# A change to a kernel

A Trainium2 kernel in Tile. Each change is traced through the code before it is run; then its result is given, and at the end why.

## The inputs

From the reference program:

~~~python
D_MODEL = 2048
BATCH = 1
SEQ = 256
DEPTH = 1
MEM_LEN = 256
CONV_CH = D_MODEL // 2
CONV_WIDTH = 31
DA_HEADS = 4
DA_HEAD_DIM = 128
DA_QK = DA_HEADS * 2 * DA_HEAD_DIM
DA_WIDTH = DA_HEADS * 2 * DA_HEAD_DIM
XA_HEADS = 4
XA_HEAD_DIM = D_MODEL // 8
XA_WIDTH = XA_HEADS * XA_HEAD_DIM
N_BRANCH = 3
D_FF = 4 * D_MODEL
ROPE_THETA = 10000.0
Q_BLOCK = 128
NORM_EPS = 1e-6
IN_SIZES = (2 * CONV_CH, DA_QK, DA_QK, DA_WIDTH, XA_WIDTH, N_BRANCH * D_MODEL)
D_IN = sum(IN_SIZES)
kernel_name = "hybrid_conformer_diffattn_memxattn_gated"
_first_inputs = setup_inputs
_narrow_inputs = setup_inputs
~~~

The reference program's inputs, by name, type and shape:

~~~text
x: float32 [1, 256, 2048]
mem: float32 [1, 256, 2048]
positions: int32 [1, 256]
g_mix: float32 [1, 2048]
w_in: float32 [1, 2048, 12288]
w_dw: float32 [1, 31, 1024]
b_dw: float32 [1, 1024]
g_conv_ln: float32 [1, 1024]
b_conv_ln: float32 [1, 1024]
w_conv_out: float32 [1, 1024, 2048]
lambda_q1: float32 [1, 128]
lambda_k1: float32 [1, 128]
lambda_q2: float32 [1, 128]
lambda_k2: float32 [1, 128]
g_subln: float32 [1, 256]
w_da_out: float32 [1, 1024, 2048]
g_mem: float32 [1, 2048]
w_mem_kv: float32 [1, 2048, 2048]
w_xa_out: float32 [1, 1024, 2048]
w_mix_out: float32 [1, 2048, 2048]
g_mlp: float32 [1, 2048]
w_up: float32 [1, 2048, 8192]
w_down: float32 [1, 8192, 2048]
g_final: float32 [2048]
~~~

## The kernel

This version passes the check below.

~~~python
from contextlib import ExitStack, nullcontext
import numpy as np
import concourse.bass as bass
import concourse.tile as tile
from concourse import mybir
from concourse.masks import make_identity
from concourse._compat import with_exitstack
F32 = mybir.dt.float32
F32R = mybir.dt.float32r
I32 = mybir.dt.int32
U32 = mybir.dt.uint32
AF = mybir.ActivationFunctionType
ALU = mybir.AluOpType
AX = mybir.AxisListType
PSUM = bass.MemoryType.PSUM
P = 128
D = 2048
S = 256
NT = S // P
CH = 1024
TAPS = 31
DH = 128
DFF = 8192
EPS = 1e-6
G = 512
KB = 2
CONV_RATE = 0.6
NORM_RATE = 1.0
WARM = 8
LAMBDA_INIT = 0.8 - 0.6
NEG = -3.0e38
TWO_PI = float(np.nextafter(np.float32(2 * np.pi), np.float32(0)))
def _turn_pieces(n):
    digits = "0.15915494309189533576888376337251436203445964574045644874766734405889679763"
    from fractions import Fraction
    rest = Fraction(digits)
    out = []
    for i in range(n):
        ulp = Fraction(1, 2 ** (14 + 12 * i))
        q = rest // ulp
        out.append(float(q * ulp))
        rest -= q * ulp
    return out
class Act:
    def __init__(self, pool, name, nkt):
        self.name = name
        self.nkt = nkt
        self.pool = pool
        self.hi_u = {}
        self.lo_u = {}
        self.tasks = [None] * nkt
    def _unit(self, d, part, kt):
        u = kt // 8
        if u not in d:
            d[u] = self.pool.tile([P, 8, S], F32R, tag="unit", name=f"{self.name}_{part}{u}")
        return d[u]
    def hi(self, kt, n=1):
        return self._unit(self.hi_u, "hi", kt)[:, kt % 8 : kt % 8 + n, :]
    def lo(self, kt, n=1):
        return self._unit(self.lo_u, "lo", kt)[:, kt % 8 : kt % 8 + n, :]
class Task:
    def __init__(self, gen, rate=1.0):
        self.gen = gen
        self.rate = rate
        self.credit = 0.0
        self.done = False
    def tick(self):
        self.credit += self.rate
        while self.credit > 0.999:
            self.credit -= 1.0
            self.step()
    def step(self):
        if not self.done:
            try:
                next(self.gen)
            except StopIteration:
                self.done = True
    def finish(self):
        while not self.done:
            self.step()
@with_exitstack
def decoder_layer_kernel(
    ctx: ExitStack,
    tc: tile.TileContext,
    x, mem, positions, g_mix, w_in, w_dw, b_dw, g_conv_ln, b_conv_ln, w_conv_out,
    lambda_q1, lambda_k1, lambda_q2, lambda_k2, g_subln, w_da_out,
    g_mem, w_mem_kv, w_xa_out, w_mix_out, g_mlp, w_up, w_down, g_final, inv_freq,
    out,
):
    nc = tc.nc
    x, mem, out = x[0], mem[0], out[0]
    w_in, w_conv_out, w_da_out, w_mem_kv = w_in[0], w_conv_out[0], w_da_out[0], w_mem_kv[0]
    w_xa_out, w_mix_out, w_up, w_down = w_xa_out[0], w_mix_out[0], w_up[0], w_down[0]
    const = ctx.enter_context(tc.tile_pool(name="const", bufs=1))
    units = ctx.enter_context(tc.tile_pool(name="units", bufs=13))
    wpool = ctx.enter_context(tc.tile_pool(name="wpool", bufs=3))
    work = ctx.enter_context(tc.tile_pool(name="work", bufs=2))
    psum = ctx.enter_context(tc.tile_pool(name="psum", bufs=2, space=PSUM))
    mark = [None]
    first_load = []
    lanes = {"t": [], "conv": [], "a0": [], "a1": []}
    def spawn(gen, lane="t", rate=1.0):
        t = Task(gen, rate)
        lanes[lane].append(t)
        return t
    def prune():
        for lane in lanes.values():
            lane[:] = [t for t in lane if not t.done]
    def side_step():
        for lane in lanes.values():
            if lane:
                lane[0].tick()
        prune()
    def later(ins, first):
        tc.add_manual_dep(
            ins.ins, first.ins.name,
            mybir.DependencyInfo(mybir.DependencyClass.NoSync, mybir.DependencyReason.DATA),
            reason="issue order",
        )
    def finish(*tasks):
        for t in tasks:
            if t is not None:
                t.finish()
    ident = const.tile([P, P], F32, name="ident")
    neg_half = const.tile([P, 8], F32, name="neg_half")
    ones = const.tile([P, P], F32, name="ones")
    with tc.high_priority():
        nc.vector.memset(neg_half, -0.5)
        nc.vector.memset(ones, 1.0 / CH)
        make_identity(nc, ident)
        pw = psum.tile([P, P], F32, tag="at", name="pw")
        for _ in range(WARM):
            nc.tensor.matmul(pw, ones, ones, start=True, stop=True)
        warm = const.tile([P, 1], F32, name="warm")
        nc.scalar.activation(warm, neg_half[:, 0:1], AF.Square)
    def transpose(dst, src):
        k = src.shape[0]
        nc.tensor.transpose(dst, src, ident[:k, :k])
    vecs = (("g_mix", g_mix), ("g_mem", g_mem), ("g_mlp", g_mlp), ("b_dw", b_dw),
            ("g_ln", g_conv_ln), ("b_ln", b_conv_ln), ("g_sub", g_subln))
    col = {}
    n_vec = 0
    for nm, ap in vecs:
        col[nm] = n_vec
        n_vec += ap.shape[1] // P
    vec = const.tile([P, n_vec], F32, name="vec")
    rows_a = const.tile([16, P], F32, name="rows_a")
    rows_b = const.tile([n_vec - 16, P], F32, name="rows_b")
    nc.scalar.dma_start(rows_a, g_mix.rearrange("o (c p) -> (o c) p", p=P))
    def columns(rows, c0):
        n = rows.shape[0]
        pv = psum.tile([P, 512], F32, tag="at", name="pv")
        transpose(pv[:, :n], rows)
        nc.vector.tensor_copy(vec[:, c0 : c0 + n], pv[:, :n])
    def vcol(nm, i):
        return vec[:, col[nm] + i : col[nm] + i + 1]
    def rsqrt_of(ss, n, dim, name):
        m = const.tile([P, n], F32, name=name + "_m")
        nc.vector.tensor_scalar(m, ss, 1.0 / dim, EPS, ALU.mult, ALU.add)
        rv = const.tile([P, n], F32, name=name)
        nc.gpsimd.tensor_tensor(rv, m, neg_half[:, :n], op=ALU.pow)
        return rv
    def both(f):
        seen = []
        def g(t, ps):
            seen.append(ps)
            if len(seen) == NT:
                f(seen)
        return g
    def by_tok(a):
        return [a[:, t, :] for t in range(NT)]
    def to_parts(src, dst, kt0, nkt, gname=None):
        for b in range(0, nkt, 2):
            ps = psum.tile([P, 2, S], F32, tag="tr", name="tr")
            for c in range(2):
                for t in range(NT):
                    transpose(ps[:, c, t * P : (t + 1) * P], src[t][:, (b + c) * P : (b + c + 1) * P])
            yield
            k = kt0 + b
            if gname is None:
                nc.scalar.copy(dst.hi(k, 2), ps)
                nc.vector.tensor_tensor(dst.lo(k, 2), ps, dst.hi(k, 2).bitcast(F32), op=ALU.subtract)
            else:
                for c in range(2):
                    g = vcol(gname, k + c)
                    nc.scalar.activation(dst.hi(k + c), ps[:, c : c + 1, :], AF.Copy, scale=g)
                for c in range(2):
                    g = vcol(gname, k + c)
                    nc.vector.scalar_tensor_tensor(
                        dst.lo(k + c), ps[:, c : c + 1, :], g, dst.hi(k + c).bitcast(F32), ALU.mult, ALU.subtract
                    )
            yield
    def block_transpose(src, dst):
        B = 32
        for q in range(P // B):
            for c in range(P // B):
                for t in range(NT):
                    nc.vector.transpose(
                        dst[c * B : (c + 1) * B, :, t * P + q * B : t * P + (q + 1) * B],
                        src[t].rearrange("p (j c k) -> p j c k", c=P // B, k=B)[q * B : (q + 1) * B, :, c, :],
                    )
            yield
    def block_transpose2(src, dst):
        B = 32
        out_v = dst.rearrange("p j (t s) -> p t j s", t=NT)
        in_v = src.rearrange("p t (j c k) -> p t j c k", c=P // B, k=B)
        for q in range(P // B):
            for c in range(P // B):
                nc.vector.transpose(
                    out_v[c * B : (c + 1) * B, :, :, q * B : (q + 1) * B], in_v[q * B : (q + 1) * B, :, :, c, :]
                )
            yield
    def to_parts_dve(src, dst, kt0, gname=None):
        st = work.tile([P, G // P, S], F32, tag="chunk", name="st", bufs=4)
        yield from (block_transpose if isinstance(src, list) else block_transpose2)(src, st)
        for b in range(0, G // P, 2):
            k = kt0 + b
            if gname is None:
                nc.scalar.copy(dst.hi(k, 2), st[:, b : b + 2, :])
                nc.vector.tensor_tensor(dst.lo(k, 2), st[:, b : b + 2, :], dst.hi(k, 2).bitcast(F32), op=ALU.subtract)
            else:
                for c in range(2):
                    nc.scalar.activation(
                        dst.hi(k + c), st[:, b + c : b + c + 1, :], AF.Copy, scale=vcol(gname, k + c)
                    )
                for c in range(2):
                    nc.vector.scalar_tensor_tensor(
                        dst.lo(k + c), st[:, b + c : b + c + 1, :], vcol(gname, k + c),
                        dst.hi(k + c).bitcast(F32), ALU.mult, ALU.subtract,
                    )
            yield
    def transpose_plain(src, dst, kt0, nkt):
        for b in range(0, nkt, 2):
            ps = psum.tile([P, 2, S], F32, tag="tr", name="tr")
            for c in range(2):
                for t in range(NT):
                    transpose(ps[:, c, t * P : (t + 1) * P], src[t][:, (b + c) * P : (b + c + 1) * P])
            yield
            nc.scalar.copy(dst[:, kt0 + b : kt0 + b + 2, :], ps)
            yield
    def group(w, r0, c0, act, evac, prep=None, split=0):
        nkt = act.nkt
        nkb = nkt // KB
        ps = [psum.tile([P, G], F32, tag="acc", name=f"acc{t}", bufs=4) for t in range(NT)]
        def products(t, kt, whi, wlo):
            hi, lo = act.hi(kt)[:, 0, :], act.lo(kt)[:, 0, :]
            tt = slice(t * P, (t + 1) * P)
            c = kt % KB
            nc.tensor.matmul(ps[t], hi[:, tt], whi[:, c, :], start=kt == 0, stop=False)
            nc.tensor.matmul(ps[t], hi[:, tt], wlo[:, c, :], start=False, stop=False)
            return nc.tensor.matmul(ps[t], lo[:, tt], whi[:, c, :], start=False, stop=kt == nkt - 1)
        held = []
        for kb in range(nkb):
            k = kb * KB
            if prep is not None:
                prep(k)
            raw = wpool.tile([P, KB, G], F32, tag="raw", name="raw", bufs=5)
            ld = nc.sync.dma_start(
                raw, w[r0 + k * P : r0 + (k + KB) * P, c0 : c0 + G].rearrange("(c p) n -> p c n", p=P)
            )
            if prep is not None and kb < 2:
                later(ld, first_load[kb])
            whi = wpool.tile([P, KB, G], F32R, tag="whi", name="whi", bufs=4)
            wlo = wpool.tile([P, KB, G], F32R, tag="wlo", name="wlo")
            with tc.high_priority():
                nc.scalar.copy(whi, raw)
                nc.vector.tensor_tensor(wlo, raw, whi.bitcast(F32), op=ALU.subtract)
            if kb >= nkb - split:
                held.append((k, whi, wlo))
                continue
            for c in range(KB):
                finish(act.tasks[k + c])
                for t in range(NT):
                    mark[0] = products(t, k + c, whi, wlo)
            side_step()
        for k, _, _ in held:
            finish(*act.tasks[k : k + KB])
        mm = None
        for t in range(NT):
            with tc.issue_after(mm.ins) if mm is not None else nullcontext():
                for k, whi, wlo in held:
                    for c in range(KB):
                        mm = products(t, k + c, whi, wlo)
            evac(t, ps[t])
    def chunk_squares(xin, ssum, c):
        junk = work.tile([P, G], F32, tag="t2k", name="junk", bufs=4)
        for t in range(NT):
            nc.scalar.activation(junk, xin[:, t, :], AF.Square, accum_out=ssum[:, t, c : c + 1])
        yield
    def load_chunk(src, c, cuts):
        xin = work.tile([P, NT, G], F32, tag="chunk", name="xin", bufs=4)
        n = G // cuts
        for i in range(cuts):
            cols = slice(c * G + i * n, c * G + (i + 1) * n)
            first_load.append(
                nc.sync.dma_start(xin[:, :, i * n : (i + 1) * n], src[:, cols].rearrange("(t p) n -> p t n", p=P))
            )
        return xin
    def sum_rsqrt(ssum, dim, name):
        tot = const.tile([P, NT], F32, name=name + "_t")
        nc.vector.tensor_reduce(tot, ssum, AX.X, ALU.add)
        return rsqrt_of(tot, NT, dim, name)
    xT = Act(units, "xT", 16)
    ss_x = const.tile([P, NT, 4], F32, name="ss_x")
    rinv = {}
    x_parts = {}
    x_squares = []
    def x_prep(k):
        c = k // 4
        if k % 4 == 0:
            xin = load_chunk(x, c, 2 if c == 0 else 1)
            if c == 0:
                columns(rows_a, 0)
            x_parts[c] = Task(to_parts(by_tok(xin), xT, c * 4, 4, "g_mix"))
            x_squares.append(spawn(chunk_squares(xin, ss_x, c)))
        for _ in range(2):
            x_parts[c].step()
    cosT = const.tile([P, NT, DH // 2], F32, name="cosT")
    sinT = const.tile([P, NT, DH // 2], F32, name="sinT")
    taps = const.tile([P, TAPS * 8], F32, name="taps")
    lam = const.tile([P, 1], F32, name="lam")
    gsub = const.tile([P, 2], F32, name="gsub")
    def load_vectors():
        for nm, ap in vecs[1:]:
            r = col[nm] - 16
            nc.sync.dma_start(rows_b[r : r + ap.shape[1] // P, :], ap.rearrange("o (c p) -> (o c) p", p=P))
            yield
        yield
        columns(rows_b, 16)
        yield
    def load_taps():
        pw = psum.tile([P, 512], F32, tag="at", name="pw")
        for h in range(2):
            transpose(pw[:, h * 124 : (h + 1) * 124], dwr[:, h, :])
        nc.vector.tensor_copy(taps, pw[:, : TAPS * 8])
        yield
    def tables():
        nc.vector.tensor_tensor(prod, lams[:, 0:2, :], lams[:, 2:4, :], op=ALU.mult)
        dots = work.tile([P, 2], F32, name="dots", bufs=1)
        nc.vector.tensor_reduce(dots, prod, AX.X, ALU.add)
        ex = work.tile([P, 2], F32, name="ex", bufs=1)
        nc.scalar.activation(ex, dots, AF.Exp)
        yield
        nc.vector.tensor_scalar(lam, ex[:, 0:1], ex[:, 1:2], LAMBDA_INIT, ALU.subtract, ALU.add)
        nc.vector.tensor_scalar_mul(gsub, vec[:, col["g_sub"] : col["g_sub"] + 2], 1.0 - LAMBDA_INIT)
        yield
        H2 = DH // 2
        posf = work.tile([P, NT], F32, name="posf", bufs=1)
        nc.vector.tensor_copy(posf, pos_i)
        tmp = work.tile([P, 8, NT, H2], F32, tag="chunk", name="tmp", bufs=4)
        ang, ah, al, turn = (tmp[:, i] for i in range(4))
        frs = [tmp[:, 4], tmp[:, 5]]
        wholes = [tmp[:, 6].bitcast(I32), tmp[:, 7].bitcast(I32)]
        turns = 0
        for t in range(NT):
            nc.vector.tensor_scalar_mul(ang[:, t, :], invf, posf[:, t : t + 1])
        yield
        nc.vector.tensor_scalar(
            ah.bitcast(U32), ang.bitcast(U32), 0xFFFFF000, None, ALU.bitwise_and
        )
        nc.vector.tensor_tensor(al, ang, ah, op=ALU.subtract)
        yield
        first = True
        for part, n in ((al, 4), (ah, 5)):
            for cst in reversed(_turn_pieces(n)):
                whole, fr = wholes[turns % 2], frs[turns % 2]
                turns += 1
                nc.vector.tensor_scalar(whole, part, cst, None, ALU.mult)
                if first:
                    nc.vector.scalar_tensor_tensor(turn, part, cst, whole, ALU.mult, ALU.subtract)
                    first = False
                else:
                    nc.vector.scalar_tensor_tensor(fr, part, cst, whole, ALU.mult, ALU.subtract)
                    nc.vector.tensor_tensor(turn, turn, fr, op=ALU.add)
                yield
        for dst, shift in ((sinT, 0.0), (cosT, 0.25)):
            whole, fr = wholes[turns % 2], frs[turns % 2]
            turns += 1
            nc.vector.tensor_scalar(whole, turn, shift, None, ALU.add)
            nc.vector.scalar_tensor_tensor(fr, turn, shift, whole, ALU.add, ALU.subtract)
            nc.scalar.activation(dst, fr, AF.Sin, scale=TWO_PI)
            yield
    uT = units.tile([P, 8, S], F32, tag="unit", name="uT")
    conv = units.tile([P, 8, S], F32, tag="unit", name="conv")
    cvT = Act(units, "cvT", 8)
    sig = {}
    def evac_b(g):
        def f(ps):
            sig[g] = work.tile([P, NT, G], F32, tag="chunk", bufs=4, name="sig")
            if g == 0:
                finish(*x_squares)
                rinv["x"] = sum_rsqrt(ss_x, D, "rinv_x")
            for t in range(NT):
                nc.scalar.activation(sig[g][:, t, :], ps[t], AF.Sigmoid, scale=rinv["x"][:, t : t + 1])
        return both(f)
    conv_tasks = []
    def conv_half(g):
        u = sig[g]
        yield from transpose_plain(by_tok(u), uT, g * 4, 4)
        cbs = range(g * 4, g * 4 + 4)
        for d in range(TAPS):
            for cb in cbs:
                i = (TAPS - 1 - d) * 8 + cb
                w = taps[:, i : i + 1]
                if d == 0:
                    ins = nc.vector.tensor_scalar(
                        conv[:, cb, :], uT[:, cb, :], w, vcol("b_dw", cb), ALU.mult, ALU.add
                    )
                else:
                    ins = nc.vector.scalar_tensor_tensor(
                        conv[:, cb, d:], uT[:, cb, : S - d], w, conv[:, cb, d:], ALU.mult, ALU.add
                    )
                later(ins, mark[0])
            yield
    def conv_norm():
        finish(*conv_tasks)
        lnt = work.tile([P, 4, S], F32, tag="chunk", name="lnt", bufs=4)
        var, std, rstd, nwt = (lnt[:, i, :] for i in range(4))
        pm = psum.tile([P, S], F32, tag="tr", name="pm")
        for h in range(2):
            hs = slice(h * P, (h + 1) * P)
            nc.vector.tensor_reduce(nwt[:, hs], conv[:, :, hs].rearrange("p c s -> p s c"), AX.X, ALU.add)
            yield
        nc.tensor.matmul(pm, ones, nwt, start=True, stop=True)
        yield
        for cb in range(8):
            nc.vector.tensor_tensor(conv[:, cb, :], conv[:, cb, :], pm, op=ALU.subtract)
            if cb % 4 == 3:
                yield
        for cb in range(8):
            sq = work.tile([P, S], F32, tag="ln", name="sq", bufs=4)
            nc.scalar.activation(sq, conv[:, cb, :], AF.Square)
            if cb == 0:
                first = sq
            else:
                nc.vector.tensor_tensor(nwt, first if cb == 1 else nwt, sq, op=ALU.add)
            if cb % 2:
                yield
        pvar = psum.tile([P, S], F32, tag="tr", name="pvar")
        nc.tensor.matmul(pvar, ones, nwt, start=True, stop=True)
        yield
        nc.vector.tensor_scalar(var, pvar, EPS, None, ALU.add)
        nc.scalar.activation(std, var, AF.Sqrt)
        yield
        nc.vector.reciprocal(rstd, std)
        yield
        nc.vector.tensor_tensor(nwt, rstd, rstd, op=ALU.mult)
        nc.vector.tensor_tensor(nwt, nwt, var, op=ALU.mult)
        nc.vector.tensor_scalar(nwt, nwt, -0.5, 1.5, ALU.mult, ALU.add)
        nc.vector.tensor_tensor(rstd, rstd, nwt, op=ALU.mult)
        yield
        for cb in range(8):
            nc.vector.tensor_tensor(conv[:, cb, :], conv[:, cb, :], rstd, op=ALU.mult)
            if cb % 4 == 3:
                yield
        for cb in range(8):
            g, b = vcol("g_ln", cb), vcol("b_ln", cb)
            sg = work.tile([P, S], F32, tag="ln", name="sg", bufs=4)
            nc.scalar.activation(sg, conv[:, cb, :], AF.Sigmoid, scale=g, bias=b)
            y = work.tile([P, S], F32, tag="ln", name="y", bufs=4)
            nc.scalar.activation(y, conv[:, cb, :], AF.Identity, scale=g, bias=b)
            yield
            nc.vector.tensor_tensor(y, y, sg, op=ALU.mult)
            nc.scalar.copy(cvT.hi(cb)[:, 0, :], y)
            nc.vector.tensor_tensor(cvT.lo(cb)[:, 0, :], y, cvT.hi(cb)[:, 0, :].bitcast(F32), op=ALU.subtract)
            yield
    def evac_a(g):
        def f(ps):
            for t in range(NT):
                nc.vector.scalar_tensor_tensor(
                    sig[g][:, t, :], ps[t], rinv["x"][:, t : t + 1], sig[g][:, t, :], ALU.mult, ALU.mult
                )
            if g == 0:
                finish(t_vec, t_taps)
            conv_tasks.append(spawn(conv_half(g), "conv", CONV_RATE))
        return both(f)
    memT = Act(units, "memT", 16)
    ss_mem = const.tile([P, NT, 4], F32, name="ss_mem")
    def load_mem(c):
        xin = load_chunk(mem, c, 1)
        yield
        yield from to_parts(by_tok(xin), memT, c * 4, 4, "g_mem")
        yield from chunk_squares(xin, ss_mem, c)
        if c == 3:
            rinv["mem"] = sum_rsqrt(ss_mem, D, "rinv_mem")
        yield
    group(w_in, 0, CH, xT, evac_b(0), prep=x_prep)
    invf = const.tile([P, DH // 2], F32, name="invf")
    later(nc.gpsimd.dma_start(invf, inv_freq.partition_broadcast(P)), mark[0])
    pos_i = const.tile([P, NT], I32, name="pos_i")
    later(nc.gpsimd.dma_start(pos_i, positions.rearrange("o (t p) -> p (o t)", p=P)), mark[0])
    scr = work.tile([P, 8, P], F32, tag="chunk", name="scr", bufs=4)
    dwr, lams, prod = scr[:124, 0:2, :], scr[:, 2:6, :], scr[:, 6:8, :]
    later(
        nc.gpsimd.dma_start(dwr, w_dw[0].rearrange("t (c p) -> (t c) p", p=P).rearrange("(h q) p -> q h p", h=2)), mark[0]
    )
    for i, ap in enumerate((lambda_q1, lambda_q2, lambda_k1, lambda_k2)):
        later(nc.gpsimd.dma_start(lams[:, i, :], ap[0].partition_broadcast(P)), mark[0])
    t_vec = spawn(load_vectors())
    t_taps = spawn(load_taps())
    group(w_in, 0, 0, xT, evac_a(0))
    t_mem = [spawn(load_mem(c)) for c in range(4)]
    memT.tasks = [t_mem[kt // 4] for kt in range(16)]
    group(w_in, 0, CH + G, xT, evac_b(1))
    group(w_in, 0, G, xT, evac_a(1))
    t_norm = spawn(conv_norm(), "conv", NORM_RATE)
    cvT.tasks = [t_norm] * 8
    kxT = units.tile([P, 8, S], F32, tag="unit", name="kxT")
    vx = units.tile([P, NT, CH], F32, tag="unit", name="vx")
    def evac_kx(g):
        def f(ps):
            if g == 0:
                finish(*t_mem)
            kx = work.tile([P, NT, G], F32, tag="chunk", bufs=4, name="kx")
            for t in range(NT):
                nc.scalar.activation(kx[:, t, :], ps[t], AF.Copy, scale=rinv["mem"][:, t : t + 1])
            kx_tasks.append(spawn(block_transpose2(kx, kxT[:, g * 4 : g * 4 + 4, :])))
        return both(f)
    def evac_vx(g):
        def f(ps):
            for t in range(NT):
                nc.scalar.activation(vx[:, t, g * G : (g + 1) * G], ps[t], AF.Copy, scale=rinv["mem"][:, t : t + 1])
        return both(f)
    kx_tasks = []
    t_tables = spawn(tables())
    for g in range(2):
        group(w_mem_kv, 0, g * G, memT, evac_kx(g))
    for g in range(2):
        group(w_mem_kv, 0, CH + g * G, memT, evac_vx(g))
    xqT = units.tile([P, 8, S], F32, tag="unit", name="xqT")
    xq_tasks = []
    def evac_xq(g):
        def f(ps):
            xq = work.tile([P, NT, G], F32, tag="chunk", bufs=4, name="xq")
            for t in range(NT):
                nc.scalar.activation(xq[:, t, :], ps[t], AF.Copy, scale=rinv["x"][:, t : t + 1])
            xq_tasks.append(spawn(block_transpose2(xq, xqT[:, g * 4 : g * 4 + 4, :])))
        return both(f)
    for g in range(2):
        group(w_in, 0, 5120 + g * G, xT, evac_xq(g))
    xaT = Act(units, "xaT", 8)
    def cross_head(h):
        ps = psum.tile([P, NT, S], F32, tag="at", name="xs")
        for t in range(NT):
            for db in range(2):
                nc.tensor.matmul(
                    ps[:, t, :], xqT[:, 2 * h + db, t * P : (t + 1) * P], kxT[:, 2 * h + db, :],
                    start=db == 0, stop=db == 1,
                )
        yield
        nm = work.tile([P, NT], F32, tag="nm", name="xnm")
        nc.vector.tensor_reduce(nm, ps, AX.X, ALU.max)
        nc.vector.tensor_scalar_mul(nm, nm, -1.0 / 16)
        yield
        p = work.tile([P, NT, S], F32, tag="t2k", name="xp", bufs=4)
        z = work.tile([P, NT], F32, tag="z", name="xz")
        for t in range(NT):
            nc.scalar.activation(
                p[:, t, :], ps[:, t, :], AF.Exp, bias=nm[:, t : t + 1], scale=1.0 / 16, accum_out=z[:, t : t + 1]
            )
        yield
        rz = work.tile([P, NT], F32, tag="rz", name="xrz")
        nc.vector.reciprocal(rz, z)
        for t in range(NT):
            nc.scalar.activation(p[:, t, :], p[:, t, :], AF.Copy, scale=rz[:, t : t + 1])
        yield
        pt = psum.tile([P, 2, S], F32, tag="at", name="xpt")
        for mb in range(2):
            for t in range(NT):
                transpose(pt[:, mb, t * P : (t + 1) * P], p[:, t, mb * P : (mb + 1) * P])
        yield
        pT = work.tile([P, 2, S], F32, tag="t2k", name="xpT", bufs=4)
        nc.scalar.copy(pT, pt)
        yield
        po = psum.tile([P, 2, S], F32, tag="at", name="xo")
        for db in range(2):
            for mb in range(2):
                c0 = h * 256 + db * P
                nc.tensor.matmul(po[:, db, :], vx[:, mb, c0 : c0 + P], pT[:, mb, :], start=mb == 0, stop=mb == 1)
        yield
        nc.scalar.copy(xaT.hi(2 * h, 2), po)
        nc.vector.tensor_tensor(xaT.lo(2 * h, 2), po, xaT.hi(2 * h, 2).bitcast(F32), op=ALU.subtract)
        yield
    def cross():
        finish(*kx_tasks, *xq_tasks)
        for h in range(4):
            yield from cross_head(h)
    t_cross = spawn(cross(), "a0")
    xaT.tasks = [t_cross] * 8
    qT = units.tile([P, 8, S], F32, tag="unit", name="qT")
    kT = units.tile([P, 8, S], F32, tag="unit", name="kT")
    vda = units.tile([P, NT, CH], F32, tag="unit", name="vda")
    qk_tasks = []
    def evac_rope(dst, g):
        def f(ps):
            finish(t_tables)
            H2 = DH // 2
            rot = work.tile([P, NT, G], F32, tag="chunk", bufs=4, name="rot")
            for t in range(NT):
                sc = rinv["x"][:, t : t + 1]
                cs = cosT[:, t, :].unsqueeze(1).to_broadcast([P, 8, H2])
                sn = sinT[:, t, :].unsqueeze(1).to_broadcast([P, 8, H2])
                pv8 = ps[t].rearrange("p (a d) -> p a d", d=H2)
                ac = work.tile([P, 8, H2], F32, tag="t2k", name="ropec", bufs=4)
                as_ = work.tile([P, 8, H2], F32, tag="t2k", name="ropes", bufs=4)
                nc.vector.scalar_tensor_tensor(ac, pv8, sc, cs, ALU.mult, ALU.mult)
                nc.vector.scalar_tensor_tensor(as_, pv8, sc, sn, ALU.mult, ALU.mult)
                c2 = ac.rearrange("p (m h) d -> p m h d", h=2)
                s2 = as_.rearrange("p (m h) d -> p m h d", h=2)
                o2 = rot[:, t, :].rearrange("p (m h d) -> p m h d", h=2, d=H2)
                nc.vector.tensor_tensor(o2[:, :, 0, :], c2[:, :, 0, :], s2[:, :, 1, :], op=ALU.subtract)
                nc.vector.tensor_tensor(o2[:, :, 1, :], c2[:, :, 1, :], s2[:, :, 0, :], op=ALU.add)
            qk_tasks.append(spawn(transpose_plain(by_tok(rot), dst, g * 4, 4)))
        return both(f)
    def evac_v(g):
        def f(ps):
            for t in range(NT):
                nc.scalar.activation(vda[:, t, g * G : (g + 1) * G], ps[t], AF.Copy, scale=rinv["x"][:, t : t + 1])
        return both(f)
    for g in range(2):
        group(w_in, 0, 2048 + g * G, xT, evac_rope(qT, g))
    for g in range(2):
        group(w_in, 0, 3072 + g * G, xT, evac_rope(kT, g))
    ready_v = []
    daT = Act(units, "daT", 8)
    def diff_head(h):
        s_sb = []
        sall = work.tile([P, 768], F32, name="score", bufs=2)
        for t in range(NT):
            nk = (t + 1) * P
            ps = psum.tile([P, 2, S], F32, tag="at", name="ds")
            for m in range(2):
                nc.tensor.matmul(
                    ps[:, m, :nk], qT[:, 2 * h + m, t * P : (t + 1) * P], kT[:, 2 * h + m, :nk],
                    start=True, stop=True,
                )
            sc = sall[:, 256 * t : 256 * t + 2 * nk].rearrange("p (m k) -> p m k", m=2)
            nc.scalar.activation(sc, ps[:, :, :nk], AF.Copy, scale=float(DH) ** -0.5)
            nc.gpsimd.affine_select(
                sc[:, :, t * P : nk], sc[:, :, t * P : nk], pattern=[[0, 2], [-1, P]],
                compare_op=ALU.is_ge, fill=NEG, base=0, channel_multiplier=1,
            )
            s_sb.append(sc)
            yield
        nms, zs = [], []
        for t in range(NT):
            nm = work.tile([P, 2], F32, tag="nm", name="dnm")
            nc.vector.tensor_reduce(nm, s_sb[t], AX.X, ALU.max, negate=True)
            nms.append(nm)
        yield
        for t in range(NT):
            z = work.tile([P, 2], F32, tag="z", name="dz")
            for m in range(2):
                nc.scalar.activation(
                    s_sb[t][:, m, :], s_sb[t][:, m, :], AF.Exp, bias=nms[t][:, m : m + 1], accum_out=z[:, m : m + 1]
                )
            zs.append(z)
        yield
        for t in range(NT):
            rz = work.tile([P, 2], F32, tag="rz", name="drz")
            nc.vector.reciprocal(rz, zs[t])
            zs[t] = rz
        for t in range(NT):
            nc.vector.tensor_scalar(
                s_sb[t][:, 1, :], s_sb[t][:, 1, :], zs[t][:, 1:2], lam, ALU.mult, ALU.mult
            )
        for t in range(NT):
            nc.vector.scalar_tensor_tensor(
                s_sb[t][:, 0, :], s_sb[t][:, 0, :], zs[t][:, 0:1], s_sb[t][:, 1, :], ALU.mult, ALU.subtract
            )
        yield
        while not ready_v:
            yield
        blocks = [(0, 0), (1, 0), (1, 1)]
        pt = psum.tile([P, 3, P], F32, tag="at", name="dpt")
        for i, (t, kb) in enumerate(blocks):
            transpose(pt[:, i, :], s_sb[t][:, 0, kb * P : (kb + 1) * P])
        yield
        aT = work.tile([P, 3, P], F32, tag="t2k", name="aT", bufs=4)
        nc.scalar.copy(aT, pt)
        yield
        po = psum.tile([P, NT, S], F32, tag="at", name="do")
        for i, (t, kb) in enumerate(blocks):
            nc.tensor.matmul(
                po[:, t, :], aT[:, i, :], vda[:, kb, h * 256 : (h + 1) * 256], start=kb == 0, stop=kb == t
            )
        yield
        ss = work.tile([P, NT], F32, tag="oss", name="oss")
        o = work.tile([P, NT, S], F32, tag="t2k", name="o", bufs=4)
        for t in range(NT):
            nc.scalar.activation(o[:, t, :], po[:, t, :], AF.Square, accum_out=ss[:, t : t + 1])
        ms = work.tile([P, NT], F32, tag="oms", name="oms")
        nc.vector.tensor_scalar(ms, ss, 1.0 / 256, EPS, ALU.mult, ALU.add)
        ro = work.tile([P, NT], F32, tag="oro", name="oro")
        nc.gpsimd.tensor_tensor(ro, ms, neg_half[:, :NT], op=ALU.pow)
        yield
        for t in range(NT):
            nc.scalar.activation(o[:, t, :], po[:, t, :], AF.Copy, scale=ro[:, t : t + 1])
        yield
        pt2 = psum.tile([P, 2, S], F32, tag="at", name="dot")
        for eb in range(2):
            for t in range(NT):
                transpose(pt2[:, eb, t * P : (t + 1) * P], o[:, t, eb * P : (eb + 1) * P])
        yield
        for eb in range(2):
            kt = 2 * h + eb
            nc.scalar.activation(daT.hi(kt)[:, 0, :], pt2[:, eb, :], AF.Copy, scale=gsub[:, eb : eb + 1])
        for eb in range(2):
            kt = 2 * h + eb
            nc.vector.scalar_tensor_tensor(
                daT.lo(kt)[:, 0, :], pt2[:, eb, :], gsub[:, eb : eb + 1], daT.hi(kt)[:, 0, :].bitcast(F32),
                ALU.mult, ALU.subtract,
            )
        yield
    def diff(h):
        finish(*qk_tasks)
        yield from diff_head(h)
    t_diff = [spawn(diff(h), f"a{h % 2}") for h in range(4)]
    daT.tasks = [t_diff[kt // 2] for kt in range(8)]
    for g in range(2):
        group(w_in, 0, 4096 + g * G, xT, evac_v(g))
    ready_v.append(True)
    gates = {}
    def gate_group(i, c):
        def f(ps):
            gates[i, c] = work.tile([P, NT, G], F32, tag="gate", name="gate", bufs=4)
            for t in range(NT):
                nc.scalar.activation(gates[i, c][:, t, :], ps[t], AF.Sigmoid, scale=rinv["x"][:, t : t + 1])
        group(w_in, 0, 6144 + i * D + c * G, xT, both(f))
    mT = Act(units, "mT", 16)
    NC4 = D // G
    def products(c):
        mg = work.tile([P, NT, G], F32, tag="chunk", bufs=4, name="mg")
        for j, (i, w, act) in enumerate(((2, w_xa_out, xaT), (1, w_da_out, daT), (0, w_conv_out, cvT))):
            def f(ps, i=i, j=j):
                for t in range(NT):
                    gt = gates[i, c][:, t, :]
                    if j == 0:
                        nc.vector.tensor_tensor(mg[:, t, :], ps[t], gt, op=ALU.mult)
                    else:
                        nc.vector.tensor_tensor(gt, ps[t], gt, op=ALU.mult)
                for t in range(NT):
                    gt = gates[i, c][:, t, :]
                    if j > 0:
                        nc.vector.tensor_tensor(mg[:, t, :], mg[:, t, :], gt, op=ALU.add)
            group(w, 0, c * G, act, both(f))
        tk = spawn(to_parts_dve(mg, mT, c * 4))
        mT.tasks[c * 4 : c * 4 + 4] = [tk] * 4
    for c in range(NC4):
        for i in range(3):
            gate_group(i, c)
        products(c)
    x1 = [units.tile([P, D], F32, tag="unit", name=f"x1_{t}") for t in range(NT)]
    for t in range(NT):
        later(nc.gpsimd.dma_start(x1[t], x[t * P : (t + 1) * P, :]), mark[0])
    gfin = units.tile([P, D], F32, tag="unit", name="gfin")
    later(nc.gpsimd.dma_start(gfin, g_final.partition_broadcast(P)), mark[0])
    x1T = Act(units, "x1T", 16)
    ss1 = const.tile([P, NT, 4], F32, name="ss1")
    def squares(src, dst, c):
        for t in range(NT):
            junk = work.tile([P, G], F32, tag="t2k", name="junk", bufs=4)
            nc.scalar.activation(junk, src[t][:, c * G : (c + 1) * G], AF.Square, accum_out=dst[:, t, c : c + 1])
    def x1_task(c):
        yield from to_parts_dve([x1[t][:, c * G : (c + 1) * G] for t in range(NT)], x1T, c * 4, "g_mlp")
        squares(x1, ss1, c)
        if c == NC4 - 1:
            rinv["mlp"] = sum_rsqrt(ss1, D, "rinv_mlp")
        yield
    for c in range(NC4):
        def f(ps, c=c):
            for t in range(NT):
                xs = x1[t][:, c * G : (c + 1) * G]
                nc.vector.tensor_tensor(xs, ps[t], xs, op=ALU.add)
            tk = spawn(x1_task(c))
            x1T.tasks[c * 4 : c * 4 + 4] = [tk] * 4
        group(w_mix_out, 0, c * G, mT, both(f))
    ss2 = const.tile([P, NT, 8], F32, name="ss2")
    def final_scale(t):
        tot = const.tile([P, 1], F32, name=f"tot{t}")
        nc.vector.tensor_reduce(tot, ss2[:, t, :], AX.X, ALU.add)
        rv = rsqrt_of(tot, 1, D, f"rinv_fin{t}")
        for c in range(NC4):
            xs = x1[t][:, c * G : (c + 1) * G]
            if c == NC4 - 1:
                nc.vector.scalar_tensor_tensor(xs, xs, rv, gfin[:, c * G : (c + 1) * G], ALU.mult, ALU.mult)
            elif c % 2 == 1:
                nc.scalar.activation(xs, xs, AF.Copy, scale=rv)
            else:
                nc.vector.tensor_scalar_mul(xs, xs, rv)
            nc.sync.dma_start(out[t * P : (t + 1) * P, c * G : (c + 1) * G], xs)
    for j in range(DFF // D):
        uu = Act(units, f"ff{j}", 16)
        for g in range(4):
            def f(ps, g=g, uu=uu):
                ru = work.tile([P, NT, G], F32, tag="chunk", bufs=4, name="ru")
                for t in range(NT):
                    nc.scalar.activation(ru[:, t, :], ps[t], AF.Relu, scale=rinv["mlp"][:, t : t + 1])
                for t in range(NT):
                    nc.scalar.activation(ru[:, t, :], ru[:, t, :], AF.Square)
                tk = spawn(to_parts_dve(ru, uu, g * 4))
                uu.tasks[g * 4 : g * 4 + 4] = [tk] * 4
            group(w_up, 0, j * D + g * G, x1T, both(f))
        for c in range(NC4):
            last = j == DFF // D - 1
            H = G // 2
            def f(t, ps, c=c, last=last):
                xs = x1[t][:, c * G : (c + 1) * G]
                if not last:
                    nc.vector.tensor_tensor(xs, ps, xs, op=ALU.add)
                    return
                for h in range(2):
                    hs = slice(h * H, (h + 1) * H)
                    nc.vector.tensor_tensor(xs[:, hs], ps[:, hs], xs[:, hs], op=ALU.add)
                for h in range(2):
                    hs = slice(h * H, (h + 1) * H)
                    junk = work.tile([P, H], F32, tag="t2k", name="junk", bufs=4)
                    i = 2 * c + h
                    nc.scalar.activation(junk, xs[:, hs], AF.Square, accum_out=ss2[:, t, i : i + 1])
                if c == NC4 - 1:
                    final_scale(t)
                else:
                    nc.vector.tensor_tensor(xs, xs, gfin[:, c * G : (c + 1) * G], op=ALU.mult)
            group(w_down, j * D, c * G, uu, f, split=3 if last and c == NC4 - 1 else 0)
_INS = ["x", "mem", "positions", "g_mix", "w_in", "w_dw", "b_dw", "g_conv_ln", "b_conv_ln", "w_conv_out",
        "lambda_q1", "lambda_k1", "lambda_q2", "lambda_k2", "g_subln", "w_da_out",
        "g_mem", "w_mem_kv", "w_xa_out", "w_mix_out", "g_mlp", "w_up", "w_down", "g_final"]
_OUT = (1, S, D)
def kernel(**inputs):
    import concourse.bacc as _bacc
    from concourse.bass_utils import run_bass_kernel_spmd as _run
    nc = _bacc.Bacc("TRN2", target_bir_lowering=False, num_devices=1)
    arrays, args = {}, []
    values = {n: np.ascontiguousarray(inputs[n]) for n in _INS}
    e = np.arange(0, DH, 2) / DH
    values["inv_freq"] = np.float32(1) / (10000.0 ** e).astype(np.float32)
    for name, a in values.items():
        arrays[f"in_{name}_dram"] = a
        args.append(nc.dram_tensor(f"in_{name}_dram", a.shape, mybir.dt.from_np(a.dtype), kind="ExternalInput").ap())
    args.append(nc.dram_tensor("out_0_dram", _OUT, F32, kind="ExternalOutput").ap())
    with tile.TileContext(nc, schedule_with_timeline_sim=True) as tc:
        decoder_layer_kernel(tc, *args)
    r = _run(nc, [arrays], core_ids=[0])
    return r.results[0]["out_0_dram"]
~~~

## The check

Each version is built for the chip and then run in the instruction-level simulator with its race detector on. The run must end, and the outputs must be finite and agree with the reference within bounds. A version can fail by a data race, a semaphore race, a deadlock, NaN or inf, wrong values, a read of memory that it has not written, or a refusal by the build. The simulator fills memory that was never written with NaN and refuses most reads of bytes that still belong to an earlier tile. Tile gives a tile its slot at its first write; tiles of one tag take their slots in the order in which the code first writes them, while other ready work may be reordered; a deadlock over slots is found when the kernel is built. The race detector takes semaphore waits and drains, with what follows from them, as order. Queue order serves between TensorE's matmuls and transposes, except in the row-tile case below; on another engine it does not order a compute instruction's write after an earlier compute instruction's read, whatever the distance. It also counts as data races, when nothing orders them, two engines on one PSUM bank and 32-partition quadrant, reads included; two matmuls from different row tiles of one tiling mode into one bank and quadrant; and two Pool instructions in which different Q7 cores both read or both write the same 16 partitions, the cores being counted from each operand's start partition. A wait on an engine's compute instruction covers its earlier compute instructions. Most reads of SBUF or PSUM bytes last written under another tensor's name are refused, padding included.

## Change 1, to the kernel above

~~~diff
--- before.py
+++ after.py
@@ -92,7 +92,7 @@
     w_in, w_conv_out, w_da_out, w_mem_kv = w_in[0], w_conv_out[0], w_da_out[0], w_mem_kv[0]
     w_xa_out, w_mix_out, w_up, w_down = w_xa_out[0], w_mix_out[0], w_up[0], w_down[0]
     const = ctx.enter_context(tc.tile_pool(name="const", bufs=1))
-    units = ctx.enter_context(tc.tile_pool(name="units", bufs=13))
+    units = ctx.enter_context(tc.tile_pool(name="units", bufs=11))
     wpool = ctx.enter_context(tc.tile_pool(name="wpool", bufs=3))
     work = ctx.enter_context(tc.tile_pool(name="work", bufs=2))
     psum = ctx.enter_context(tc.tile_pool(name="psum", bufs=2, space=PSUM))
@@ -190,29 +190,20 @@
                         dst.lo(k + c), ps[:, c : c + 1, :], g, dst.hi(k + c).bitcast(F32), ALU.mult, ALU.subtract
                     )
             yield
-    def block_transpose(src, dst):
-        B = 32
-        for q in range(P // B):
-            for c in range(P // B):
-                for t in range(NT):
-                    nc.vector.transpose(
-                        dst[c * B : (c + 1) * B, :, t * P + q * B : t * P + (q + 1) * B],
-                        src[t].rearrange("p (j c k) -> p j c k", c=P // B, k=B)[q * B : (q + 1) * B, :, c, :],
-                    )
-            yield
     def block_transpose2(src, dst):
         B = 32
         out_v = dst.rearrange("p j (t s) -> p t j s", t=NT)
         in_v = src.rearrange("p t (j c k) -> p t j c k", c=P // B, k=B)
         for q in range(P // B):
             for c in range(P // B):
-                nc.vector.transpose(
+                ins = nc.vector.transpose(
                     out_v[c * B : (c + 1) * B, :, :, q * B : (q + 1) * B], in_v[q * B : (q + 1) * B, :, :, c, :]
                 )
+                later(ins, mark[0])
             yield
     def to_parts_dve(src, dst, kt0, gname=None):
         st = work.tile([P, G // P, S], F32, tag="chunk", name="st", bufs=4)
-        yield from (block_transpose if isinstance(src, list) else block_transpose2)(src, st)
+        yield from block_transpose2(src, st)
         for b in range(0, G // P, 2):
             k = kt0 + b
             if gname is None:
@@ -750,27 +741,27 @@
         for i in range(3):
             gate_group(i, c)
         products(c)
-    x1 = [units.tile([P, D], F32, tag="unit", name=f"x1_{t}") for t in range(NT)]
-    for t in range(NT):
-        later(nc.gpsimd.dma_start(x1[t], x[t * P : (t + 1) * P, :]), mark[0])
+    x1c = [work.tile([P, NT, G], F32, name=f"x1_{c}", bufs=1) for c in range(NC4)]
+    for c in range(NC4):
+        later(
+            nc.gpsimd.dma_start(x1c[c], x[:, c * G : (c + 1) * G].rearrange("(t p) n -> p t n", p=P)), mark[0]
+        )
     gfin = units.tile([P, D], F32, tag="unit", name="gfin")
     later(nc.gpsimd.dma_start(gfin, g_final.partition_broadcast(P)), mark[0])
     x1T = Act(units, "x1T", 16)
     ss1 = const.tile([P, NT, 4], F32, name="ss1")
-    def squares(src, dst, c):
+    def x1_task(c):
+        yield from to_parts_dve(x1c[c], x1T, c * 4, "g_mlp")
         for t in range(NT):
             junk = work.tile([P, G], F32, tag="t2k", name="junk", bufs=4)
-            nc.scalar.activation(junk, src[t][:, c * G : (c + 1) * G], AF.Square, accum_out=dst[:, t, c : c + 1])
-    def x1_task(c):
-        yield from to_parts_dve([x1[t][:, c * G : (c + 1) * G] for t in range(NT)], x1T, c * 4, "g_mlp")
-        squares(x1, ss1, c)
+            nc.scalar.activation(junk, x1c[c][:, t, :], AF.Square, accum_out=ss1[:, t, c : c + 1])
         if c == NC4 - 1:
             rinv["mlp"] = sum_rsqrt(ss1, D, "rinv_mlp")
         yield
     for c in range(NC4):
         def f(ps, c=c):
             for t in range(NT):
-                xs = x1[t][:, c * G : (c + 1) * G]
+                xs = x1c[c][:, t, :]
                 nc.vector.tensor_tensor(xs, ps[t], xs, op=ALU.add)
             tk = spawn(x1_task(c))
             x1T.tasks[c * 4 : c * 4 + 4] = [tk] * 4
@@ -781,7 +772,7 @@
         nc.vector.tensor_reduce(tot, ss2[:, t, :], AX.X, ALU.add)
         rv = rsqrt_of(tot, 1, D, f"rinv_fin{t}")
         for c in range(NC4):
-            xs = x1[t][:, c * G : (c + 1) * G]
+            xs = x1c[c][:, t, :]
             if c == NC4 - 1:
                 nc.vector.scalar_tensor_tensor(xs, xs, rv, gfin[:, c * G : (c + 1) * G], ALU.mult, ALU.mult)
             elif c % 2 == 1:
@@ -805,7 +796,7 @@
             last = j == DFF // D - 1
             H = G // 2
             def f(t, ps, c=c, last=last):
-                xs = x1[t][:, c * G : (c + 1) * G]
+                xs = x1c[c][:, t, :]
                 if not last:
                     nc.vector.tensor_tensor(xs, ps, xs, op=ALU.add)
                     return
~~~

### Trace

1. Hunks in order.
 - `units` pool: bufs 13 to 11, each slot 8 KiB per partition ([P,8,256] F32).
 - `block_transpose` removed. `block_transpose2` gains `later(ins, mark[0])`, a NoSync edge on DVE transposes. `to_parts_dve` always uses `block_transpose2`.
 - `x1` (two unit tiles) becomes `x1c`, four `work` tiles of [P,2,512] F32, 4 KiB each, names x1_0..x1_3, bufs=1. The loads become four gpsimd DMAs.
 - `x1_task`, the mix evacuation, `final_scale` and the down evacuation index `x1c[c][:, t, :]`.

2. Space. Units fall by 2 x 8192 = 16384 bytes; x1c adds 4 x 4096 = 16384 bytes. The total is unchanged. Would the four tiles share one slot? Passing code keeps `rinv_x` and `rinv_mem` alive together through the same `rv = const.tile(..., name=name)` in a bufs=1 pool, so an explicit name gives its own tag. The four get four slots.

3. x1c contents. The DMA source `x[:, c*G:(c+1)*G]` as "(t p) n -> p t n" puts token t*128+p, column c*512+n at [p,t,n]. The mix evacuation adds `ps[t]` to `[:, t, :]`, and the output DMA writes `out[t*P.., c*G..]` from it. Indices match.

4. Transpose form. The list form wrote `dst[c*B.., :, t*P+q*B..]` from `src[t]` block (q, c). `block_transpose2` covers both t in one call through `(t s)` with the same q, c. x1c[c] is [P,2,512], the shape `mg` and `ru` already have. Same bytes.

5. `later` edge. `mark[0]` is always a matmul already traced, so the edge points back in the program. It is set before any call, since the first `block_transpose2` is spawned after `group(w_mem_kv, ...)`. It cannot form a cycle alone.

6. Unit slots: does every phase fit in 11? The x1 pair was live only from the mix phase on, yet the pool lost two slots for all phases. MLP phase: gfin 1 + x1T 4 + ff 4 = 9, leaving two spare. Earlier phases need a trace. Order of groups with 8 side steps each: b0, a0, b1, a1, kx0, kx1, vx0, vx1, xq0, xq1, q0, q1, k0, k1, v0, v1, then gates.

7. vx0/vx1. Live: xT 4, uT, conv, memT 4 = 10. `vx` is first written at the vx0 evacuation (11). `t_tables` (16 steps) sits ahead of `kx_tasks` in lane "t", so kxT is first written inside vx1: the 12th. It waits, but the vx1 matmuls need only memT, weights and `acc` banks, and vx already has its slot. Halfway through vx1 memT.hi0 and lo0 are released. That wait resolves.

8. q1..k1. Live: xT 4, uT, conv, vx, kxT, xqT = 9. `cross` has 8 yields a head, so head 0 writes xaT hi and lo on the last tick of q0: 11. qT is first written in q1 (12th), kT in k1 (13th). Can the cross heads go on meanwhile? They use "at", "t2k", nm, z, rz. The rope temporaries in "t2k" drain into `rot`, and rots q0, q1, k0, k1 fit the four "chunk" slots. The blocked copies into qT hold only "tr" banks, which the heads do not use. Head 3 then frees kxT, xqT and vx. This one resolves too.

9. After v1. Cross is done at step 32 (end of k1). vda is first written at the v0 evacuation. Live: xT 4, uT, conv, xaT 2, qT, kT, vda = 11, pool full. Lanes a0 and a1 hold diff(0) and diff(1), both parked at `while not ready_v: yield`.
 In gate(0,0): tick 1 pt, 2 aT, 3 po, 4 squares, 5 Copy, 6 pt2 ("dot"), 7 the daT writes. So head 0 first writes `daT.hi` (12th) and `daT.lo` (13th) with everything above still in use.

10. Who can free two slots?
 - uT: conv_half is 36 steps, two of them at rate 0.6 are about 120 side steps from b1, which ends at gate(0,0). The remaining taps are DVE work on uT and conv and can run. One slot is freed, and `daT.hi` takes it.
 - qT, kT: read by heads 2 and 3 in `nc.tensor.matmul(ps[:, m, :nk], qT..., kT...)`, into `psum.tile(..., tag="at", name="ds")`.
 - vda: read by heads 2 and 3 in `po`, also tag "at".
 The pool has bufs=2 for "at".

11. Are the two "at" slots free? Head 0's and head 1's `pt2` were each written by transposes of `o`, which need no unit. Each is read by `nc.vector.scalar_tensor_tensor(daT.lo(kt)..., pt2[:, eb, :], ...)`. kt = 0..3 all fall in `lo_u[0]`, the tile without a slot. Both pt2 tiles therefore stay held. diff(2) and diff(3) are behind diff(0) and diff(1) in their lanes, so their "ds" tiles come later in tag order and cannot get a bank. qT, kT and vda are not released.

12. The other holders.
 - conv is read until the end of conv_norm, whose last stage writes `cvT.hi/lo`, two more units, first written near side step 134, behind `daT.lo`. Blocked.
 - xaT is read by the w_xa_out groups for c = 0..3, and xT by gates up to c = 3. The c = 0 w_da_out group needs `daT.lo` in its third product. Its acc pair is held, and the w_conv_out pair behind it needs cvT. "acc" first writes keep code order, so gates of c = 1 never start. Blocked.
 Final state: xT 4 + conv + xaT 2 + qT + kT + vda + daT.hi = 11, with `daT.lo` waiting for good.

13. Does this hang on the estimate of 120 steps? If cvT came before daT, xT 4 + xaT 2 + qT + kT + vda + cvT 2 = 11 leaves none for daT. If uT finished earlier, the count above already grants that. With 13 slots the peak in step 9 is exactly 13, which agrees with the passing constant.

14. Weighing. The x1c layout, space, transposes and NoSync edges hold up. The certain fault is the smaller unit pool: a cycle of `daT.lo` waiting for qT/kT/vda, these for heads 2 and 3, these for "at" banks held by pt2, and these for `daT.lo`. A slot deadlock is found when the kernel is built, ahead of any run. Deadlock is expected.

Verdict before the run: it deadlocks (chance of passing: 6 in 100).

### Result

The version deadlocked.

~~~text
DeadlockException: Deadlock detected!
Tile daT_lo0_3557 (needed by I-3558, InstTensorScalarPtr from kernel.py::701) is waiting for a slot of tag 'unit' of pool 'units' (bufs=11); all of that tag's slots are held by conv_101, daT_hi0_3554, kT_2060, qT_2059, vda_2061, xT_hi0_116, xT_hi1_236, xT_lo0_119, xT_lo1_239, xaT_hi0_2270, xaT_lo0_2272.
Tile ds_3609 (needed by I-3610, InstMatmult from kernel.py::624) is waiting for a slot of tag 'at' of pool 'psum' (bufs=2); all of that tag's slots are held by dot_3522, dot_3527.
Tile y_4200 (needed by I-4201, InstActivation from kernel.py::452) is waiting for a slot of tag 'ln' of pool 'work' (bufs=4); all of that tag's slots are held by sg_4198, y_4059, y_4110, y_4153.
Tile whi_4253 (needed by I-4255, InstTensorCopy from kernel.py::257) is waiting for a slot of tag 'whi' (without tag= or offset=, a tile's tag is its name) of pool 'wpool' (bufs=4); all of that tag's slots are held by whi_4161, whi_4182, whi_4204, whi_4225.
Tile raw_4353 (needed by I-4354, InstDMACopy from kernel.py::249) is waiting for a slot of tag 'raw' (without tag= or offset=, a tile's tag is its name) of pool 'wpool' (bufs=5); all of that tag's slots are held by raw_4223, raw_4251, raw_4293, raw_4311, raw_4329.
Tile wlo_4226 (needed by I-4228, InstTensorTensor from kernel.py::258) is waiting for a slot of tag 'wlo' (without tag= or offset=, a tile's tag is its name) of pool 'wpool' (bufs=3); all of that tag's slots are held by wlo_4162, wlo_4183, wlo_4205.
If the tiles on a line above must be live at the same time, raise bufs= for their tag or give some of them another tag.
  line 832, in kernel: with tile.TileContext(nc, schedule_with_timeline_sim=True) as tc:
~~~

## Trying a fix

Steps 9 to 14 found this cycle: daT_lo0_3557 lacks a twelfth slot under bufs=11; ds_3609 lacks a bank, held by dot_3522 and dot_3527. Restoring bufs=13 costs 16384 bytes, supplied by putting the x1c tiles in the four finished "gate" slots.

~~~diff
--- before.py
+++ after.py
@@ -93,5 +93,5 @@
     w_xa_out, w_mix_out, w_up, w_down = w_xa_out[0], w_mix_out[0], w_up[0], w_down[0]
     const = ctx.enter_context(tc.tile_pool(name="const", bufs=1))
-    units = ctx.enter_context(tc.tile_pool(name="units", bufs=11))
+    units = ctx.enter_context(tc.tile_pool(name="units", bufs=13))
     wpool = ctx.enter_context(tc.tile_pool(name="wpool", bufs=3))
     work = ctx.enter_context(tc.tile_pool(name="work", bufs=2))
@@ -742,5 +742,5 @@
             gate_group(i, c)
         products(c)
-    x1c = [work.tile([P, NT, G], F32, name=f"x1_{c}", bufs=1) for c in range(NC4)]
+    x1c = [work.tile([P, NT, G], F32, tag="gate", name=f"x1_{c}", bufs=4) for c in range(NC4)]
     for c in range(NC4):
         later(
~~~

Thirteen units hold the eleven listed tiles, daT.lo and one more, as in the passing kernel. Every gate tile is last used in products(3), before the x1c loads in code, so four 4096-byte slots serve four x1c tiles and the space total equals the passing one. gfin, x1T and one ff set need 1 + 4 + 4 = 9 units. The new NoSync edges on the transposes point back, but remain untried past this deadlock; they are the main risk. Chance of passing: 88 in 100.

The patched version passed the check.

The pass confirms that 13 units and shared "gate" slots suffice, and it cures the fault, though not run on a chip. It gives up the cut to `bufs=11` and the loads' own slots: each x1c load now waits for a gate tile's release. "Every gate tile is last used in products(3)" is false: a gate tile's last use is in `products(c)` of its own c. The NoSync edges passed only with the rest, not alone.

## Why change 1 failed

The rule comes from the statement of the check: a slot is given at first write, in code order within a tag. So a tile that waits for a slot also holds back the tiles behind it in its tag, and it keeps the PSUM tile that its write reads. Before the change, 13 slots covered the peak, so `daT.lo` got its slot and heads 2 and 3 could run.

On a chip. The build stops while the instructions are being ordered, so no program exists and nothing reaches a chip.

On a chip. The build stops while the instructions are being ordered, so no program exists and nothing reaches a chip.

The trace in hindsight. The forecast was right, and by the true cause. Steps 9 to 11 decided it.
Step 7 is false: "`kxT` is first written inside vx1: the 12th". `t_tables` takes one step in kx0, eight in kx1 and seven in vx0, so the first transpose into kxT falls on the last side step of vx0. kxT is the 11th and vx, written at the vx0 evacuation, the 12th. That wait can still end when vx1 releases memT's first units.
Step 12 is off: "near side step 134". Conv takes 120 side steps and `cvT.hi` is written on the 17th step of `conv_norm`, so 137; still after daT at 119.
Step 13's cvT-first order is not run. The patched version passed with 13 units, which agrees with the count in step 9.

To carry over. When a change lowers the bufs of a shared tag, even if it also moves tiles out of that tag, recount the live tiles of every phase at each first write. A count above bufs is only a wait if the readers that free a slot can still run. So check whether those readers need slots, PSUM slots included, that the waiting write or the work behind it holds.
